# A change to a kernel

A Trainium2 kernel in raw Bass. Each change is traced through the code before it is run; then its result is given, and at the end why.

## The inputs

From the reference program:

~~~python
D_MODEL = 1024
BATCH = 1
SEQ = 512
DEPTH = 1
N_META = 16
HEAD_DIM = 64
SWA_Q_HEADS = D_MODEL // (2 * HEAD_DIM)
SWA_KV_HEADS = max(SWA_Q_HEADS // 4, 1)
SWA_GROUP = SWA_Q_HEADS // SWA_KV_HEADS
FOX_HEADS = D_MODEL // (2 * HEAD_DIM)
SWA_Q_W = SWA_Q_HEADS * HEAD_DIM
SWA_KV_W = SWA_KV_HEADS * HEAD_DIM
FOX_W = FOX_HEADS * HEAD_DIM
D_MIX = SWA_Q_W + FOX_W
OFF_QA = SWA_Q_W
OFF_KA = OFF_QA + SWA_KV_W
OFF_VA = OFF_KA + SWA_KV_W
OFF_QB = OFF_VA + FOX_W
OFF_KB = OFF_QB + FOX_W
OFF_VB = OFF_KB + FOX_W
D_PROJ = OFF_VB + FOX_HEADS
WINDOW = 128
BLOCK = 128
N_BUCKETS = 32
MAX_DISTANCE = 128
D_FF = -(-8 * D_MODEL // (3 * 256)) * 256
EPS = 1e-6
NEG_INF = -1e30
DEPTH_2 = 2
CONF_WIDTH = 512
CONF_KERNEL = 31
SC_WIDTH = 512
SC_KERNEL = 3
MLA_HEADS = 8
QK_NOPE = 64
QK_ROPE = 32
V_HEAD = 64
Q_LORA = 384
KV_LORA = 256
MLA_WIDTH = MLA_HEADS * V_HEAD
ROPE_THETA = 10000.0
Q_BLOCK = 128
N_BRANCH = 3
LN_EPS = 1e-5
RMS_EPS = 1e-6
ADA_SCALE = 0.5
def setup_inputs(seed=0):
    out = dict(first_inputs(seed))
    for name, value in second_inputs(seed + 1).items():
        if name != "x":
            out[name + "_2"] = value
    return out
def setup_inputs(seed=0):
    import zlib
    import numpy as np
    out = dict(_drawn_inputs(seed))
    spreads = {}
    factors = {'sinks': 8.0,
     'b_ada_2': 4.742,
     'conv_a_w_2': 3.335,
     'conv_a_b_2': 8.0,
     'ln_a_g_2': 8.0,
     'ln_a_b_2': 8.0,
     'w_a_out_2': 3.112,
     'q_norm_g_2': 8.0,
     'kv_norm_g_2': 8.0,
     'w_uq_2': 8.0,
     'w_ukv_2': 5.327,
     'w_c_out_2': 5.282}
    for name, (base, spread) in spreads.items():
        noise = np.random.default_rng([zlib.crc32(name.encode()), seed]).standard_normal(out[name].shape)
        drawn = base * np.exp(spread * noise) if base else spread * noise
        out[name] = __import__('jax').numpy.asarray(drawn.astype(out[name].dtype))
    for name, factor in factors.items():
        out[name] = (out[name] * factor).astype(out[name].dtype)
    return out
~~~

## The kernel

This version passes the check below. Parts that the changes do not touch are left out, as marked.

~~~python
import math
from contextlib import ExitStack
import numpy as np
import concourse.bass as bass
from concourse import mybir
ALU = mybir.AluOpType
ACT = mybir.ActivationFunctionType
AX = mybir.AxisListType
F32 = mybir.dt.float32
F32R = mybir.dt.float32r
I32 = mybir.dt.int32
P = 128
T = 512
NM = 16
D = 1024
KD = D // P
DH = 64
HEADS = 8
# ... lines 19 to 23 left out
KC = CA // P
# ... lines 25 to 36 left out
L_LAT, L_CG, L_UQ, L_UKV, L_A, L_B, L_M, L_WO = 0, 3, 5, 7, 8, 14, 22, 40
# ... lines 38 to 51 left out
class Tally:
# ... lines 53 to 56 left out
    def val(self, extra=0):
        return self.base + (self.n + extra)
class Fills:
    def __init__(self, base0=0, base1=0):
        self.f = [Tally(base0), Tally(base1)]
    def take(self, b):
        self.f[b].add()
        return self.f[b].val()
# ... lines 65 to 127 left out
def program(nc, a, out):
    ctx = ExitStack()
    with ctx:
# ... lines 131 to 165 left out
        rope_q = sb("rope_q", [P, T])
# ... lines 167 to 170 left out
        tmp = sb("tmp", [P, 2, T])
# ... lines 172 to 239 left out
        Q = sb("Q", [P, HEADS, T], offset=R0)
        K = sb("K", [P, HEADS, T])
        Vc = sb("Vc", [P, NB, T])
# ... lines 243 to 249 left out
        cg = sb("cg", [P, KC, T])
# ... lines 251 to 254 left out
        va = tmp[:, :, :].rearrange("p a n -> p (a n)")[:, 0:NM + T]
        lat = sb("lat", [P, 5, T], offset=o_ain)
        lat_h = sb("lat_h", [P, 5, T], F32R, offset=o_pc)
        lat_l = sb("lat_l", [P, 5, T], F32R)
# ... lines 259 to 269 left out
        m = sb("m", [P, KD, T], offset=o_m)
        assert at[0] <= o_yc
        gt = sb("gt", [P, 4, T], offset=R0)
        assert at[0] <= o_cacc
        gt2 = sb("gt2", [P, 4, T], offset=o_yb)
        ya_h = sb("ya_h", [P, KC, T], F32R, offset=o_cg)
        ya_l = sb("ya_l", [P, KC, T], F32R)
        ps = ctx.enter_context(nc.psum_tensor("ps", [P, 8 * T], F32))
        def bank(b, n=T, p0=0, p1=P, c0=0):
            return ps[p0:p1, b * T + c0:b * T + c0 + n]
        def vec(L, c):
# ... lines 281 to 286 stand in the diff
        meta_in = sem("meta_in")
        logits_full = sem("logits_full")
        logits_read = sem("logits_read")
        x_in = [sem(f"x_in{i}") for i in range(4)]
        w_landed = [sem(f"w_landed{i}") for i in range(NBUF)]
        w_hi_done = sem("w_hi_done")
        w_lo_done = sem("w_lo_done")
        tile_full = sem("tile_full")
        slot_done = sem("slot_done")
        bank_read = [sem("bank_read0"), sem("bank_read1")]
        sq_ready = sem("sq_ready")
# ... lines 298 to 396 left out
        def _(pool):
            pool.dma_start(ident[:, :], a["ident"]).then_inc(first_in, 16)
            pool.dma_start(vec1[:, :], a["vec1"]).then_inc(first_in, 16)
            for i, pad in enumerate((Vm[:, :], PTm[:, :, :], Ka[0][DH:P, :], Ka[1][0:DH, :], Kb[DH:P, :, :])):
# ... lines 401 to 404 left out
            for dst, src in ((mask, "mask"), (vec2, "vec2"), (ropec, "ropec"), (cum_tri, "cum_tri")):
                view = dst[:, :, :] if len(dst.shape) == 3 else dst[:, :]
# ... lines 407 to 410 left out
            def add_up(n, norm, tiles):
# ... lines 412 to 418 left out
                for j, (src, ready, count) in enumerate(tiles[2:]):
                    pool.wait_ge(ready, count)
                    pool.wait_ge(sq_added, n + (j + 2))
                    nc.gpsimd.tensor_tensor(acc[:, :], acc[:, :], src, ALU.add).then_inc(sq_added, 1)
            def squares(k0, n, ready):
                return [(sq[:, (k0 + j) % 2, :], sq_ready, ready + (j + 1)) for j in range(n)]
# ... lines 425 to 430 left out
            nc.gpsimd.memset(Qb[DH:P, :, :], 0.0).then_inc(rows_zero, 1)
            def skew(dst, c0, n):
                src = scratch[:, c0:c0 + P * (ROW - 1)].rearrange("h (p r) -> p h r", r=ROW - 1)[:, :, 0:n]
                pool.dma_start(dst, src).then_inc(bias_in, 16)
# ... lines 435 to 454 left out
            for L in range(LAYERS):
# ... lines 456 to 462 left out
                pool.sem_inc(pool_step, 1)
                nc.gpsimd.tensor_copy(K[DH:P, :, :], krope[DH:P, 0:1, :].to_broadcast([DH, HEADS, T])
                                      ).then_inc(kpe_spread, 1)
                pool.wait_ge(kpe_spread, L + 1)
                add_up(n + 5, norm + 2, [(cacc[:, j, :], conv_done, KC * L + (j + 1)) for j in range(KC)])
                add_up(n + (5 + KC), norm + 3, squares(0, KC, nsq + 5))
                add_up(n + (5 + 2 * KC), norm + 4,
                       [(h[:, j, :], bank_read[j % 2], FILL1[j % 2] + FILL2 * L + (FILL2 - 4 + j // 2 + 1))
                        for j in range(EARLY)])
                add_up(n + (5 + 2 * KC + EARLY), norm + 5, squares(0, KD - 1, nsq + (5 + KC)))
                pool.wait_ge(sum_full, norm + 6)
# ... lines 474 to 481 stand in the diff
            def mm3(o_, whi, wlo, xhi, xlo, start, stop):
                nc.tensor.matmul(o_, whi, xhi, start=start, stop=False)
                nc.tensor.matmul(o_, whi, xlo, start=False, stop=False)
                return nc.tensor.matmul(o_, wlo, xhi, start=False, stop=stop)
            def keep_busy(n, o_, cols=P):
                for _ in range(n):
                    nc.tensor.matmul(o_, ident[:, :], mask[:, 0:cols], start=True, stop=True)
            def split_ready(g, part=3):
                pe.wait_ge(w_lo_done, 4 * g + part + 1)
            def w(g, c0, n=P):
                return w_hi[:, g % NBUF, c0:c0 + n], w_lo[:, g % NBUF, c0:c0 + n]
            def pair_tile(g, j, fills, xwait=None, xh=Xh[:, :, :], xl=Xl[:, :, :]):
                wait_fill(fills, j)
                for k in range(KD):
                    if xwait is not None:
                        pe.wait_ge(*xwait(k))
                    whi, wlo = w(g, k * 2 * P + j * P)
                    last = mm3(bank(j), whi, wlo, xh[:, k, :], xl[:, k, :], k == 0, k == KD - 1)
# ... lines 500 to 523 left out
            def spread(n, b):
                pe.wait_ge(diag_done, n)
                for t in range(NB):
                    last = nc.tensor.matmul(bank(b, P, c0=P * t), ones[:, :], tmp[:, 1, t * P:(t + 1) * P],
# ... lines 528 to 537 left out
            def joined(k, half):
                c = slice(HALF * half, HALF * (half + 1))
                return Xh1[:, k, c], Xl1[:, k, c]
            def keys_tile(g, j, first_row):
                wait_fill(fills, j)
                for k in range(KD):
                    if k == 4:
                        bias_row(first_row)
                    whi, wlo = w(g, k * 2 * P + j * P)
                    for half in range(2):
                        last = mm3(bank(2 * j + half, HALF), whi, wlo, *joined(k, half), k == 0, k == KD - 1)
# ... lines 549 to 564 left out
            for k in range(KD):
                pe.wait_ge(lo_done, k + 1)
                split_ready(0, k // 2)
                for j in range(2):
                    whi, wlo = w(0, k * 2 * P + j * P)
                    for half in range(2):
                        last = mm3(bank(2 * j + half, HALF), whi, wlo, *joined(k, half), k == 0, k == KD - 1)
# ... lines 572 to 575 left out
            for half in range(2):
                for k in range(KD):
                    last = mm3(bank(B_O + half, HALF, 0, 8), wf_hi[:, k, :], wf_lo[:, k, :], *joined(k, half),
# ... lines 579 to 599 left out
            for b in range(2):
                pe.wait_ge(bank_read[b], fills.f[b].val())
            pe.wait_ge(v_read, 1)
            wait_fill(fills, 0)
            for g in (3, 4):
                split_ready(g)
                for t in range(NB):
                    for kk in range(4):
                        k = 4 * (g - 3) + kk
                        whi, wlo = w(g, kk * T, T)
                        c = slice(NM + t * P, NM + (t + 1) * P)
                        last = mm3(bank(2 + t), Xh1[:, k, c], Xl1[:, k, c],
                                   whi, wlo, k == 0, k == KD - 1)
                    if g == 4:
                        last.then_inc(tile_full, 1)
                for kk in range(4):
                    k = 4 * (g - 3) + kk
                    whi, wlo = w(g, kk * T, T)
                    last = mm3(bank(0, T, 0, NM), Xh1[:, k, 0:NM], Xl1[:, k, 0:NM], whi, wlo, k == 0, k == KD - 1)
# ... lines 619 to 676 left out
            def values(j):
# ... lines 678 to 682 left out
                cols = slice(P + DH * hd, P + DH * (hd + 1)) if hd < HEADS else slice(DH * e, DH * (e + 1))
                head = bank(B_O + hd // 2 % 2, T, DH * e, DH * (e + 1)).rearrange("p (b q) -> p b q", b=NB)
# ... lines 685 to 700 left out
            q2_fills = [fills.f[b].val(1) for b in range(2)]
            qa_fills = [fills.f[i % 2].val(2 + i // 2) for i in range(QA_TILES)]
            done = 0
            def dense(until):
                nonlocal done
                for i in range(done, until):
# ... lines 707 to 710 left out
                    if g < S_OF:
                        whi, wlo = w(g, k * 2 * P + j * P)
                        xh, xl = Xh1[:, k, NM:NM + T], Xl1[:, k, NM:NM + T]
                    else:
                        if tile == Q2_TILES + QA_TILES:
                            pe.wait_ge(o_lo, k + 1)
                        whi, wlo = w(g, k * T + j * P)
                        xh, xl = oh[k], ol[k]
                    last = mm3(bank(tile % 2), whi, wlo, xh, xl, k == 0, k == n - 1)
# ... lines 720 to 722 left out
            def window_step(k, tiles):
                pe.wait_ge(o_lo, 4 + k + 1)
                for j in tiles:
                    if k == 0 and j < 2:
                        wait_fill(fills, j)
                    whi, wlo = w(S_OW, k * T + j * P)
                    last = mm3(bank(j), whi, wlo, oh[4 + k], ol[4 + k], k == 0, k == 3)
# ... lines 730 to 735 left out
            for b in range(2):
                pe.wait_ge(bank_read[b], fills.f[b].val())
# ... lines 738 to 758 left out
            for j in range(4):
                pe.wait_ge(bank_read[j % 2], fills.f[j % 2].val(-1))
                fills.take(j % 2)
                for k in range(4):
                    whi, wlo = w(S_OW + 1, k * T + j * P)
                    last = mm3(bank(j), whi, wlo, oh[4 + k], ol[4 + k], k == 0, k == 3)
                last.then_inc(slot_done if j == 3 else tile_full, 1)
            def two_slots(g, ready, b0, norm=None):
                split_ready(g)
                for k in range(KD):
                    pe.wait_ge(lo_done, ready + k + 1)
                    if norm is not None and k == KD - 1:
                        token_sums(norm, (norm + 1) * KD, (), B_ST)
                    for i in range(4):
# ... lines 773 to 776 left out
                        whi, wlo = w(g + i // 2, k * 2 * P + i % 2 * P)
                        last = mm3(bank(b0 + i), whi, wlo, Xh[:, k, :], Xl[:, k, :], k == 0, k == KD - 1)
# ... lines 779 to 789 left out
            for g in range(S_GU + 2, S_DOWN):
                split_ready(g)
                for j in range(2):
                    pe.wait_ge(bank_read[j], fills.f[j].val(-1))
                    fills.take(j)
                    for k in range(KD):
                        whi, wlo = w(g, k * 2 * P + j * P)
                        last = mm3(bank(2 * ((g - S_GU) % 2) + j), whi, wlo, Xh[:, k, :], Xl[:, k, :],
                                   k == 0, k == KD - 1)
                    last.then_inc(tile_full if j == 0 else slot_done, 1)
            def down_bank(j):
                if j in (0, 2):
                    pe.wait_ge(bank_read[0], fills.f[0].val())
                if j == 1:
                    pe.wait_ge(bank_read[1], fills.f[1].val(-1))
                if j in (6, 3):
                    pe.wait_ge(bank_read[1], fills.f[1].val())
            def down_slot(q):
                g = S_DOWN + q
                split_ready(g)
                def product(kk, j):
                    r = 2 * (q % 2) + kk
                    whi, wlo = w(g, kk * D + j * P)
                    return mm3(bank(j), whi, wlo, act_h[:, r, :], act_l[:, r, :],
# ... lines 814 to 839 left out
            for L in range(LAYERS):
                fills = Fills(FILL1[0] + FILL2 * L, FILL1[1] + FILL2 * L)
                G = SLOTS1 + SLOTS2 * L
# ... lines 843 to 847 left out
                two_slots(G, split0, 2)
                split_ready(G + 2)
                for j in range(2):
                    fills.f[j].add(2)
                    for k in range(KD):
                        whi, wlo = w(G + 2, k * 2 * P + j * P)
                        last = mm3(bank(LAT_BANK[4 + j]), whi, wlo, Xh[:, k, :], Xl[:, k, :], k == 0, k == KD - 1)
                    last.then_inc(tile_full if j == 0 else slot_done, 1)
                    if j == 0:
                        sums(nsum, nadd + 3)
                pair_slot(G + L_CG, fills)
                sums(nsum + 1, nadd + 5)
                pair_slot(G + (L_CG + 1), fills)
                for s in range(2):
                    g = G + (L_UQ + s)
                    split_ready(g)
# ... lines 864 to 893 stand in the diff
                        if j == 0:
                            split_ready(G + (L_A + i))
                        pair_tile(G + (L_A + i), j, fills).then_inc(tile_full if j == 0 else slot_done, 1)
                for hd in range(HEADS):
                    for b in range(NB):
                        if hd:
                            pe.wait_ge(pt2_done, U0 + (NB * (hd - 1) + b + 1))
                        nc.tensor.matmul(bank(2 + b, P * (b + 1)), Q[:, hd, b * P:(b + 1) * P],
                                         K[:, hd, 0:P * (b + 1)], start=True, stop=True).then_inc(s2_full, 1)
                    half_slot(hd, 0)
                    for b in range(NB):
# ... lines 905 to 908 left out
                        last.then_inc(t2_full, 1)
                    half_slot(hd, 1)
                    pe.wait_ge(pt2_done, U0 + NB * (hd + 1))
                    if hd and hd % 2 == 0:
                        pe.wait_ge(t_ready, split0 + (KD + 5 + hd // 2))
                    for b in range(NB):
                        for k in range(b + 1):
                            last = nc.tensor.matmul(bank(B_O, P, DH * (hd % 2), DH * (hd % 2 + 1), c0=P * b),
                                                    Vc[:, k, DH * hd:DH * (hd + 1)],
                                                    PTc[:, P * (tri(b) + k):P * (tri(b) + k + 1)],
                                                    start=k == 0, stop=k == b)
# ... lines 920 to 934 stand in the diff
                        s = L_M + 6 * br + 3 * half
                        pair_slot(G + s, fills)
                        pair_slot(G + (s + 1), fills)
                        y_slot(s + 2, yh, yl, KD + 5 + KC * (br + 1))
                for s in range(4):
                    pair_slot(G + (L_M + 12 + s), fills)
# ... lines 941 to 947 stand in the diff
                    for j in range(2):
                        wait_fill(fills, j)
                        for k in range(KD):
                            if s == 0 and j == 0:
                                pe.wait_ge(lo_done, split0 + (KD + 5 + 3 * KC + k + 1))
                            if 2 * s + j == EARLY and k == KD - 3:
                                sums(nsum + 4, nadd + (5 + 2 * KC + EARLY))
                            whi, wlo = w(g, k * 2 * P + j * P)
                            last = mm3(bank(j), whi, wlo, Xh[:, k, :], Xl[:, k, :], k == 0, k == KD - 1)
                        last.then_inc(tile_full if j == 0 else slot_done, 1)
                def block_sums(b, src, start, stop=False):
# ... lines 959 to 963 left out
                pe.wait_ge(bank_read[0], fills.f[0].val())
# ... lines 965 to 968 left out
                pe.wait_ge(bank_read[1], fills.f[1].val())
# ... lines 970 to 972 left out
                for i in range(2):
                    pe.wait_ge(diag_done, SPREADS1 + 2 * L + i + 1)
                    for t in range(NB):
                        last = nc.tensor.matmul(bank(B_O + i, P, c0=P * t), ones[:, :], tmp[:, i, t * P:(t + 1) * P],
# ... lines 977 to 982 left out
        def _(sc):
            def act_(o_, i_, f, **kw):
                return nc.scalar.activation(o_, i_, f, **kw)
            def slot_hi(g, part=None):
# ... lines 987 to 992 left out
                last = act_(w_hi[:, g % NBUF, c], w_raw[:, g % NBUF, c], ACT.Copy)
# ... lines 994 to 1001 left out
            def hi(dst, n, k, src=None):
                sc.wait_ge(t_ready, n + 1)
                act_(dst, tmp[:, k % 2, :] if src is None else src, ACT.Copy).then_inc(hi_done, 1)
            def full(tf, g, last):
                if last:
                    sc.wait_ge(slot_done, g + 1)
                else:
                    tf.add()
                    sc.wait_ge(tile_full, tf.val())
# ... lines 1011 to 1016 left out
            def bias_row(hd):
                sc.wait_ge(brow_full, hd + 1)
                act_(brow[:, hd, 0:ROW_W], bank(4, ROW_W), ACT.Copy)
                act_(brow[:, hd, ROW_W:ROW], bank(5, ROW_M), ACT.Copy).then_inc(brow_done, 1)
# ... lines 1021 to 1025 left out
            for j in range(KD):
                sc.wait_ge(x_in[j // 2], 16)
                square(h[:, j, :], j, j)
                if j == 1:
                    sc.wait_ge(meta_in, 32)
                    act_(sqm[:, :, :], metaT[:, :, :], ACT.Square, scale=D ** -0.5).then_inc(meta_sq, 1)
                    act_(wf_hi[:, :, :], wf[:, :, :], ACT.Copy).then_inc(wf_ready, 1)
# ... lines 1033 to 1043 left out
            full(tf, 0, False)
            sc.wait_ge(pads_zero, 5)
            for kv in range(2):
                r = slice(DH * kv, DH * (kv + 1))
                act_(Ka[kv][r, 0:HALF], bank(0, HALF, DH * kv, DH * (kv + 1)), ACT.Copy)
                last = act_(Ka[kv][r, HALF:2 * HALF], bank(1, HALF, DH * kv, DH * (kv + 1)), ACT.Copy)
            last.then_inc(bank_read[0], 1)
            full(tf, 0, True)
            act_(va[:, 0:HALF], bank(2, HALF), ACT.Copy).then_inc(bank_read[1], 1)
            act_(va[:, HALF:2 * HALF], bank(3, HALF), ACT.Copy).then_inc(va_copied, 1)
            slot_hi(2)
            sc.wait_ge(logits_full, 1)
            act_(cum[:, 0:HALF], bank(B_O, HALF, 0, 8), ACT.Copy)
            act_(cum[:, HALF:2 * HALF], bank(B_ST, HALF, 0, 8), ACT.Copy).then_inc(logits_read, 1)
            def keys_read(s, j):
                full(tf, s, j == 1)
                for e in range(2):
                    hd = 4 * (s - 1) + 2 * j + e
                    for half in range(2):
                        last = act_(Kb[0:DH, hd, HALF * half:HALF * (half + 1)],
                                    bank(2 * j + half, HALF, DH * e, DH * (e + 1)), ACT.Copy)
# ... lines 1065 to 1087 left out
            act_(rope_q[:, :], sq[:, 0, :], ACT.Sin).then_inc(rope_done, 1)
            tf.add(NB)
            sc.wait_ge(slot_done, 5)
            act_(Vm[0:NM, P:P + T], bank(0, T, 0, NM), ACT.Copy).then_inc(bank_read[0], 1)
            def queries_read(hd0, b):
                for e in range(2):
                    last = act_(Qb[0:DH, hd0 + e, :], bank(b, T, DH * e, DH * (e + 1)), ACT.Copy, scale=-0.125)
# ... lines 1095 to 1097 left out
            for j in range(2):
                full(tf, 5, j == 1)
# ... lines 1100 to 1114 left out
            def turned_copy(j):
# ... lines 1116 to 1120 left out
                act_(PT[:, j % 2, 0:n], ps[:, c + 2 * P:c + 2 * P + n], ACT.Copy)
                act_(PTm[0:NM, j % 2, :], ps[0:NM, c:c + 2 * P], ACT.Copy).then_inc(pt_done, 1)
            def out_hi(i):
# ... lines 1124 to 1126 left out
                act_(oh[i], bank(B_O + i % 2), ACT.Copy).then_inc(o_hi, 1)
            def dense_read(t):
                last = t % 2 == 1 if t < Q2_TILES + QA_TILES else (t - Q2_TILES - QA_TILES) % 4 == 3
                g = S_Q2 + t // 2 if t < Q2_TILES + QA_TILES else S_OF + (t - Q2_TILES - QA_TILES) // 4
                full(tf, g, last)
                if t < Q2_TILES:
                    queries_read(4 + 2 * t, t % 2)
                elif t < Q2_TILES + QA_TILES:
                    act_(Qa[:, t - Q2_TILES, :], bank(t % 2), ACT.Copy, scale=-0.125).then_inc(bank_read[t % 2], 1)
                else:
                    act_(y1[:, t - Q2_TILES - QA_TILES, :], bank(t % 2), ACT.Copy).then_inc(bank_read[t % 2], 1)
# ... lines 1138 to 1152 left out
            for s in range(S_OW, S_GU):
                for j in range(4):
                    full(tf, s, j == 3)
# ... lines 1156 to 1171 left out
            act_(R[:, :], bank(B_O), ACT.Copy).then_inc(r_copied, 1)
            sc.wait_ge(c_in, 16)
            act_(cact[:, :], cact[:, :], ACT.Silu).then_inc(cact_done, 1)
            def down_hi(q):
                if q >= 2:
                    sc.wait_ge(slot_done, q + (S_DOWN - 1))
                for kk in range(2):
                    act_(act_h[:, 2 * (q % 2) + kk, :], act[:, 2 * q + kk, :], ACT.Copy).then_inc(ah_done, 1)
            f0, f1 = FILL1[0] - KF, FILL1[1] - KF
            for t in range(KF):
# ... lines 1182 to 1185 left out
                act_(sgate[:, t % 2, :], tmp[:, t % 2, :], ACT.Silu).then_inc(sgate_done, 1)
# ... lines 1187 to 1195 left out
            for j in range(KD):
                full(tf, SLOTS1 - 1, j == KD - 1)
# ... lines 1198 to 1208 left out
            for L in range(LAYERS):
                G = SLOTS1 + SLOTS2 * L
# ... lines 1211 to 1215 left out
                def next_hi(s):
                    slot_hi(G + s)
                if L:
                    next_hi(1)
                for j in range(KD):
                    hi(Xh[:, j, :], split0 + j, j, Xf[:, j, :])
                next_hi(2)
                for k in range(5):
                    if k == 4:
                        next_hi(L_CG)
                        next_hi(L_CG + 1)
                    full(tf, G + k // 2, k % 2 == 1)
# ... lines 1228 to 1240 stand in the diff
                next_hi(L_CG + 2)
                for j in range(2):
                    full(tf, G + (L_CG + 1), j == 1)
                    act_(cg[:, 2 + j, :], bank(j), ACT.Silu).then_inc(bank_read[j], 1)
                for s in range(2):
                    next_hi(L_UQ + s + 1)
                    tf.add(3)
                next_hi(L_UKV + 1)
# ... lines 1249 to 1260 stand in the diff
                        return
                    if i >= 4:
                        full(tf, G + (L_A + i), j == 1)
                        act_(ag[:, 2 * (i - 4) + j, :], bank(j), ACT.Silu).then_inc(bank_read[j], 1)
                    elif j == 0:
                        full(tf, G + (L_A + i), False)
                        if i:
                            sc.wait_ge(bank_read[1], b1 + (13 + i))
                        act_(sig, bank(0), ACT.Sigmoid).then_inc(bank_read[0], 1)
                for hd in range(HEADS):
                    if hd < 6:
                        next_hi(L_A + hd + 1)
# ... lines 1273 to 1278 left out
                    for b in range(NB):
# ... lines 1280 to 1282 left out
                        act_(PTc[:, P * tri(b):P * tri(b + 1)], bank(2 + b, P * (b + 1)), ACT.Copy
                             ).then_inc(pt2_done, 1)
                    a_tile(hd, 1)
                    if hd and hd % 2 == 0:
                        i = hd // 2 - 1
                        hi(yc_h[:, i, :], split0 + (KD + 5 + i), KD + 5 + i)
                hi(yc_h[:, 3, :], split0 + (KD + 8), KD + 8)
                for s in range(8):
                    next_hi(L_B + s + 1)
                    full(tf, G + (L_B + s), False)
                    sc.wait_ge(bank_read[1], b1 + (L_BANK1 + s - 1))
                    act_(btmp[:, s % 2, :], bank(0), ACT.Copy if s < 4 else ACT.Silu).then_inc(bank_read[0], 1)
# ... lines 1295 to 1308 stand in the diff
                for br in range(2):
# ... lines 1310 to 1326 stand in the diff
                                 bias=vec(L, V_LAB + t)).then_inc(ya_act, 1)
                    if s == 2:
                        for t in range(KC):
                            hi(ya_h[:, t, :], split0 + (KD + 13 + t), KD + 13 + t)
                for s in range(2):
                    next_hi(L_M + 17 + s)
                    tf.add(3)
                    for j in range(4 * s, 4 * s + 4):
                        sc.wait_ge(t_ready, split0 + (KD + 17 + j + 1))
                        act_(Xh[:, j, :], m[:, j, :], ACT.Copy).then_inc(hi_done, 1)
                act_(warm[:, :], eps[:, 0:1], ACT.Sqrt)
# ... lines 1338 to 1343 left out
                for s in range(4):
                    next_hi(L_WO + s + 1)
# ... lines 1346 to 1357 left out
        def _(ve):
            own = Chain(ve, dve_own)
            def tt(o_, a_, b_, op):
                return nc.vector.tensor_tensor(o_, a_, b_, op)
# ... lines 1362 to 1373 left out
            def rest(n, k, xh, xl, src=None):
                ve.wait_ge(hi_done, n + 1)
                tt(xl, tmp[:, k % 2, :] if src is None else src, xh, ALU.subtract).then_inc(lo_done, 1)
            def split(items, n0, k0):
                for i, (pre, _, _) in enumerate(items):
                    if not (isinstance(n0, int) and n0 + i < 2):
                        ve.wait_ge(lo_done, n0 + (i - 1))
                    pre(tmp[:, (k0 + i) % 2, :]).then_inc(t_ready, 1)
# ... lines 1382 to 1393 left out
            def full(tf, g, last):
                if last:
                    ve.wait_ge(slot_done, g + 1)
                else:
                    tf.add()
                    ve.wait_ge(tile_full, tf.val())
# ... lines 1400 to 1405 left out
            def token_roots(norm):
                ve.wait_ge(rt_done, norm + 1)
                own.link(nc.vector.reciprocal(ri[:, :], rs[:, :]))
                for t in range(NB):
                    last = ts(tmp[:, 1, t * P:(t + 1) * P], ident[:, :], ri[:, t:t + 1], None, ALU.mult)
# ... lines 1411 to 1492 left out
            own.link(ts(rope_q[:, :], rope_q[:, :], ropec[:, 3:4], None, ALU.mult))
            nc.vector.memset(rope_q[0:DH, :], 1.0).then_inc(ada_done, 1)
# ... lines 1495 to 1543 left out
            for s in range(S_OW, S_GU):
                for j in range(4):
                    full(tf, s, j == 3)
# ... lines 1547 to 1564 left out
            for j in range(KD):
                own.link(stt(tmp[:, j % 2, :], y1[:, j, :], vec1[:, KD + j:KD + j + 1], bank(5), ALU.mult, ALU.mult))
                tt(h[:, j, :], h[:, j, :], tmp[:, j % 2, :], ALU.add).then_inc(t_ready, 1)
# ... lines 1568 to 1578 left out
            def ada_column(t, half, par, prod):
                ve.wait_ge(adaw_in[par], 16 * half + 16)
# ... lines 1581 to 1590 left out
            for t in range(KF):
                full(tf, S_GU + t, False)
                b = 2 * (t % 2)
                tt(tmp[:, t % 2, :], bank(b), R[:, :], ALU.mult).then_inc(bank_read[0], 1)
# ... lines 1595 to 1641 left out
            for j in range(KD):
                if j >= KD - 2:
                    ve.wait_ge(down_read, j - (KD - 3))
                own.link(tt(tmp[:, j % 2, :], y[:, j, :], bank(1), ALU.mult))
                own.link(tt(h[:, j, :], h[:, j, :], tmp[:, j % 2, :], ALU.add))
# ... lines 1647 to 1654 left out
            for L in range(LAYERS):
                own = Chain(ve, dve_own, OWN1 + OWN2 * L)
                tf = Tally(TF1 + TF2 * L)
                G = SLOTS1 + SLOTS2 * L
# ... lines 1659 to 1661 left out
                def next_lo(s):
                    slot_lo(G + s)
                def ada_col(c):
                    return ada[:, bass.ds(24 * L + c, 1)]
                for s in range(1, 3):
                    next_lo(s + 1)
                tf.add(3)
                ve.wait_ge(slot_done, G + 3)
                tt(krope[64:96, 0, :], bank(B_O, T, 64, 96), rope_q[64:96, :], ALU.mult)
                tt(krope[64:96, 1, :], bank(B_O, T, 96, P), rope_q[96:P, :], ALU.mult).then_inc(bank_read[1], 1)
                bf.f[0].add(3)
                bf.f[1].add(3)
                ve.wait_ge(bank_read[1], bf.f[1].val())
                own.link(tt(krope[64:96, 0, :], krope[64:96, 0, :], krope[64:96, 1, :], ALU.add))
                ts(krope[64:96, 0, :], krope[64:96, 0, :], -MLA_SCALE, None, ALU.mult).then_inc(kpe_done, 1)
                def latents(norm, j0, j1, g0):
                    inv_root(norm)
                    split([((lambda o_, j=j: stt(o_, lat[:, j, :], vec(L, g0 + j - j0), R[:, :], ALU.mult, ALU.mult)),
                            lat_h[:, j, :], lat_l[:, j, :]) for j in range(j0, j1)], split0 + (KD + j0), KD + j0)
                next_lo(L_CG + 1)
                latents(nsum, 0, 3, V_QG)
                latents(nsum + 1, 3, 5, V_KG)
                next_lo(L_CG + 2)
                tf.add(2)
                bf.f[0].add(2)
                bf.f[1].add(2)
                for s in range(2):
# ... lines 1689 to 1695 stand in the diff
                bf.f[0].add(4)
                bf.f[1].add(4)
                U0 = NB * HEADS * L
                nc.vector.memset(ain[:, :, 0:TAPS - 1], 0.0)
                def max2(hd, b):
                    n = P * (b + 1)
                    ve.wait_ge(consts_in, 16 * N_CONST)
                    ve.wait_ge(s2_full, U0 + (NB * hd + b + 1))
                    ve.sem_inc(scores_seen, 1)
                    nc.vector.tensor_tensor_reduce(bank(2 + b, n), bank(2 + b, n), mask[:, NM + 384 - P * b:NM + 384 + P],
                                                   1.0, 3e38, ALU.add, ALU.min, nmax[:, b:b + 1]).then_inc(max2_done, 1)
                def norm2(hd, b):
                    p = Pc[:, P * tri(b):P * tri(b + 1)]
                    ve.wait_ge(exp2_done, U0 + (NB * hd + b + 1))
                    own.link(nc.vector.reciprocal(rinv[:, b:b + 1], rsum[:, b:b + 1]))
                    ts(p, p, rinv[:, b:b + 1], None, ALU.mult).then_inc(p2_done, 1)
                def gate_c(i):
                    ve.wait_ge(pv2_done, HEADS * L + 2 * (i + 1))
                    split([((lambda o_: tt(o_, bank(B_O), cg[:, i, :], ALU.mult)), yc_h[:, i, :], yc_l[:, i, :])],
                          split0 + (KD + 5 + i), KD + 5 + i)
                for hd in range(HEADS):
                    if hd < 6:
                        next_lo(L_A + hd + 1)
                    max2(hd, 0)
                    for b in range(NB):
# ... lines 1721 to 1726 stand in the diff
                        bf.take(1)
                        ve.wait_ge(bank_read[0], bf.take(0))
                        tt(ain[:, hd, TAPS - 1:TAPS - 1 + T], sig, bank(1), ALU.mult).then_inc(bank_read[1], 1)
                    elif hd < 6:
# ... lines 1731 to 1738 stand in the diff
                def conv_taps(n):
                    for t, k in taps[:n]:
                        src = ain[:, t, k:k + T]
                        if k == 0:
                            ins = ts(cacc[:, t, :], src, vec(L, V_CAW + TAPS * t), vec(L, V_CAB + t), ALU.mult, ALU.add)
                        else:
                            own.need(tap_marks[t])
                            ins = stt(cacc[:, t, :], src, vec(L, V_CAW + TAPS * t + k), cacc[:, t, :],
                                      ALU.mult, ALU.add)
                        if k == TAPS - 1:
                            ins.then_inc(conv_done, 1)
# ... lines 1750 to 1753 left out
                for s in range(8):
                    next_lo(L_B + s + 1)
# ... lines 1756 to 1758 left out
                    ve.wait_ge(slot_done, G + (L_B + s + 1))
                    if s < 4:
                        tt(bx[:, s, CB - 1:CB - 1 + T], btmp[:, s % 2, :], bank(1), ALU.mult).then_inc(bank_read[1], 1)
                    else:
                        i, c, gb = s - 4, btmp[:, 2, :], btmp[:, 3, :]
                        tt(gb, btmp[:, s % 2, :], bank(1), ALU.mult).then_inc(bank_read[1], 1)
                        if i == 0:
                            ve.wait_ge(bank_read[1], bf.f[1].val())
# ... lines 1767 to 1770 left out
                        tt(tmp[:, (KD + 9 + i) % 2, :], c, gb, ALU.mult).then_inc(t_ready, 1)
                        if i:
                            rest(split0 + (KD + 8 + i), KD + 8 + i, yb_h[:, i - 1, :], yb_l[:, i - 1, :])
                    conv_taps(8 if s < 4 else 6)
                rest(split0 + (KD + 12), KD + 12, yb_h[:, 3, :], yb_l[:, 3, :])
                def merge_tiles(s, half, g_, br):
                    sums_at = []
                    for j in range(4):
                        full(tf, G + s, j == 3)
                        mj = m[:, 4 * half + j, :]
                        bf.take(j % 2)
                        if br == 1 and j >= 2:
                            own.need(sums_at[j - 2])
# ... lines 1784 to 1792 stand in the diff
                                ins.then_inc(t_ready, 1)
                                if 4 * half + j:
                                    m_rest(4 * half + j - 1)
                            else:
                                sums_at.append(own.mark(ins))
                def m_rest(j):
                    rest(split0 + (KD + 17 + j), 0, Xh[:, j, :], Xl[:, j, :], src=m[:, j, :])
                for br in range(2):
                    for half in range(2):
                        s = L_M + 6 * br + 3 * half
                        for e in range(2):
                            next_lo(s + e + 1)
                            conv_taps(9 if e == 0 else 8)
                            tf.add(1)
                            bf.take(0)
                            bf.take(1)
                        next_lo(s + 3)
# ... lines 1810 to 1816 stand in the diff
                    if s == 0:
                        ve.wait_ge(sum_full, nsum + 3)
                        for t in range(KC):
                            stt(cacc[:, t, :], bank(B_ST), -1.0 / CA, cacc[:, t, :], ALU.mult, ALU.add
                                ).then_inc(zc_ready, 1)
                        ve.wait_ge(zc_ready, (KC + EARLY) * L + KC)
# ... lines 1823 to 1828 stand in the diff
                        def gated(o_, t):
                            ve.wait_ge(ya_act, KC * L + (t + 1))
                            return tt(o_, cacc[:, t, :], ag[:, t, :], ALU.mult)
                        split([((lambda o_, t=t: gated(o_, t)), ya_h[:, t, :], ya_l[:, t, :]) for t in range(KC)],
                              split0 + (KD + 13), KD + 13)
                for half in range(2):
                    next_lo(L_M + 17 + half)
                    merge_tiles(L_M + 16 + half, half, (gt, gt2)[half], 2)
                m_rest(KD - 1)
                for s in range(4):
                    next_lo(L_WO + s + 1)
                    for j in range(2):
# ... lines 1841 to 1849 left out
                        full(tf, G + (L_WO + s), j == 1)
# ... lines 1851 to 1854 left out
                        if jj == EARLY + 1:
                            for b in range(2):
                                ve.wait_ge(bank_read[b], bf.f[b].val())
                            tt(R[:, :], h[:, jj - 1, :], h[:, jj, :], ALU.add).then_inc(mean_added, 1)
                        if jj == EARLY + 2:
                            ve.wait_ge(bank_read[j], bf.f[j].val())
# ... lines 1861 to 1864 left out
                for t in range(NB):
                    last = ts(tmp[:, 0, t * P:(t + 1) * P], ident[:, :], delta[:, t:t + 1], None, ALU.mult)
# ... lines 1867 to 1872 left out
                for t in range(NB):
                    last = ts(tmp[:, 1, t * P:(t + 1) * P], ident[:, :], ri[:, t:t + 1], None, ALU.mult)
# ... lines 1875 to 1899 left out
def _constants():
# ... lines 1901 to 1906 left out
    c["outside"] = np.full((1, 8), -BIG, f)
# ... lines 1908 to 1931 left out
def _stream(x):
# ... lines 1933 to 1947 left out
    heads = [np.concatenate([r(DH * i, DH), r(DH * (4 + i), DH)]) for i in range(4)]
# ... lines 1949 to 1951 left out
    for r0 in (0, 512):
        for half in range(2):
            rows4(w_out[rows], r0, r(512 * half, 512))
# ... lines 1955 to 1959 left out
    for l in range(LAYERS):
# ... lines 1961 to 1976 left out
        nope = [_tile(ukv, np.concatenate([r(256 * i, DH), r(256 * i + 128, DH)])) for i in range(4)]
        v = _tile(ukv, np.concatenate([r(128 * hd + DH, DH) for hd in range(8)]))
# ... lines 1979 to 1987 left out
        def g_slot(br, i):
            pair(w, r(ml + D * br + 256 * i), r(ml + D * br + 256 * i + 128))
        def y_slot(name, half):
            slots.append(_slot([_tile(np.asarray(x[name])[l], r(512 * half, 512))]))
        for br, name in ((2, "w_c_out_2"), (1, "w_b_out_2")):
            for half in range(2):
                g_slot(br, 2 * half)
                g_slot(br, 2 * half + 1)
                y_slot(name, half)
        for i in range(4):
            g_slot(0, i)
        for half in range(2):
            y_slot("w_a_out_2", half)
# ... lines 2001 to 2041 left out
~~~

## The check

Each version is built for the chip and then run in the instruction-level simulator with its race detector on. The run must end, and the outputs must be finite and agree with the reference within bounds. A version can fail by a data race, a semaphore race, a deadlock, NaN or inf, wrong values, a read of memory that it has not written, or a refusal by the build. The simulator fills memory that was never written with NaN and refuses most reads of bytes that still belong to an earlier tile.

## Change 1, to the kernel above

~~~diff
--- before.py
+++ after.py
@@ -281,6 +281,7 @@
             return vec2[:, bass.ds(L, 1), c]
         B_O, B_ST = 6, 7
         LAT_BANK = (2, 3, 4, 5, 0, 6)
+        VC_BANK = (4, 5, 0, 1)
         consts_in = sem("consts_in")
         tables_in = sem("tables_in")
         first_in = sem("first_in")
@@ -474,8 +475,8 @@
                 pool.sem_inc(sq_added, 1)
         @block.tensor
         def _(pe):
-            def wait_fill(fills, b):
-                v = fills.f[b].val()
+            def wait_fill(fills, b, lag=0):
+                v = fills.f[b].val(-lag)
                 if not (isinstance(v, int) and v == 0):
                     pe.wait_ge(bank_read[b], v)
                 fills.take(b)
@@ -864,30 +865,30 @@
                     if s == 0:
                         pe.wait_ge(lo_done, split0 + (KD + 3))
                     for j in range(4):
-                        wait_fill(fills, j % 2)
+                        wait_fill(fills, j % 2, 0 if s == 0 and j < 2 else 1)
                         for k in range(3):
                             whi, wlo = w(g, k * 4 * P + j * P)
-                            last = mm3(bank(j % 2), whi, wlo, lat_h[:, k, :], lat_l[:, k, :], k == 0, k == 2)
+                            last = mm3(bank(j), whi, wlo, lat_h[:, k, :], lat_l[:, k, :], k == 0, k == 2)
                         last.then_inc(slot_done if j == 3 else tile_full, 1)
                 g = G + L_UKV
                 split_ready(g)
                 pe.wait_ge(lo_done, split0 + (KD + 5))
                 for j in range(4):
-                    wait_fill(fills, j % 2)
+                    wait_fill(fills, j % 2, 1)
                     for k in range(2):
                         whi, wlo = w(g, k * 4 * P + j * P)
-                        last = mm3(bank(j % 2), whi, wlo, lat_h[:, 3 + k, :], lat_l[:, 3 + k, :], k == 0, k == 1)
+                        last = mm3(bank(j), whi, wlo, lat_h[:, 3 + k, :], lat_l[:, 3 + k, :], k == 0, k == 1)
                     last.then_inc(tile_full, 1)
                 for t in range(NB):
-                    wait_fill(fills, t % 2)
+                    wait_fill(fills, t % 2, 1)
                     for k in range(2):
                         whi, wlo = w(g, D + k * T, T)
-                        last = mm3(bank(t % 2), lat_h[:, 3 + k, t * P:(t + 1) * P], lat_l[:, 3 + k, t * P:(t + 1) * P],
+                        last = mm3(bank(VC_BANK[t]), lat_h[:, 3 + k, t * P:(t + 1) * P], lat_l[:, 3 + k, t * P:(t + 1) * P],
                                    whi, wlo, k == 0, k == 1)
                     last.then_inc(slot_done if t == NB - 1 else tile_full, 1)
                 U0 = NB * HEADS * L
                 for b in range(2):
-                    pe.wait_ge(bank_read[b], fills.f[b].val())
+                    pe.wait_ge(bank_read[b], fills.f[b].val(-1))
                 pe.wait_ge(kpe_spread, L + 1)
                 def half_slot(i, j):
                     if i < 6:
@@ -920,15 +921,15 @@
                     last.then_inc(pv2_done, 1)
                 for s in range(L_B, L_M):
                     pair_slot(G + s, fills)
-                def y_slot(s, yh, yl, ready):
+                def y_slot(s, yh, yl, ready, follows=False):
                     split_ready(G + s)
                     for j in range(4):
-                        wait_fill(fills, j % 2)
+                        wait_fill(fills, j % 2, 1 if follows or j >= 2 else 0)
                         for k in range(KC):
                             if j == 0:
                                 pe.wait_ge(lo_done, split0 + (ready - KC + 1 + k))
                             whi, wlo = w(G + s, k * 4 * P + j * P)
-                            last = mm3(bank(j % 2), whi, wlo, yh[:, k, :], yl[:, k, :], k == 0, k == KC - 1)
+                            last = mm3(bank(j), whi, wlo, yh[:, k, :], yl[:, k, :], k == 0, k == KC - 1)
                         last.then_inc(slot_done if j == 3 else tile_full, 1)
                 for br, (yh, yl) in enumerate(((yc_h, yc_l), (yb_h, yb_l))):
                     for half in range(2):
@@ -941,7 +942,7 @@
                     if s < 2:
                         sums(nsum + (2 + s), nadd + (5 + KC * (s + 1)))
                 for s in range(2):
-                    y_slot(L_M + 16 + s, ya_h, ya_l, KD + 5 + 3 * KC)
+                    y_slot(L_M + 16 + s, ya_h, ya_l, KD + 5 + 3 * KC, s == 1)
                 for s in range(4):
                     g = G + (L_WO + s)
                     split_ready(g)
@@ -1228,13 +1229,14 @@
                     square(bank(LAT_BANK[k]), nadd + k, k, 3 * P if k < 3 else 2 * P)
                     act_(lat[:, k, :], bank(LAT_BANK[k]), ACT.Copy).then_inc(bank_read[k % 2], 1)
                 root(nsum)
+                full(tf, G + L_CG, False)
+                act_(cg[:, 0, :], bank(0), ACT.Silu).then_inc(bank_read[0], 1)
                 for j in range(3):
                     hi(lat_h[:, j, :], split0 + (KD + j), KD + j)
                 sc.wait_ge(kpe_done, L + 1)
                 act_(krope[96:P, 0, :], krope[64:96, 0, :], ACT.Copy).then_inc(kpe_both, 1)
-                for j in range(2):
-                    full(tf, G + L_CG, j == 1)
-                    act_(cg[:, j, :], bank(j), ACT.Silu).then_inc(bank_read[j], 1)
+                full(tf, G + L_CG, True)
+                act_(cg[:, 1, :], bank(1), ACT.Silu).then_inc(bank_read[1], 1)
                 root(nsum + 1)
                 for j in range(3, 5):
                     hi(lat_h[:, j, :], split0 + (KD + j), KD + j)
@@ -1249,12 +1251,12 @@
                 for j in range(4):
                     full(tf, G + L_UKV, False)
                     for e in range(2):
-                        last = act_(K[0:DH, 2 * j + e, :], bank(j % 2, T, DH * e, DH * (e + 1)), ACT.Copy,
+                        last = act_(K[0:DH, 2 * j + e, :], bank(j, T, DH * e, DH * (e + 1)), ACT.Copy,
                                     scale=-MLA_SCALE)
                     last.then_inc(bank_read[j % 2], 1)
                 for t in range(NB):
                     full(tf, G + L_UKV, t == NB - 1)
-                    act_(Vc[:, t, :], bank(t % 2), ACT.Copy).then_inc(bank_read[t % 2], 1)
+                    act_(Vc[:, t, :], bank(VC_BANK[t]), ACT.Copy).then_inc(bank_read[t % 2], 1)
                 U0 = NB * HEADS * L
                 def a_tile(i, j):
                     if i >= 6:
@@ -1295,14 +1297,15 @@
                     if s >= 5:
                         hi(yb_h[:, s - 5, :], split0 + (KD + 9 + s - 5), KD + 9 + s - 5)
                 hi(yb_h[:, 3, :], split0 + (KD + 12), KD + 12)
-                for j in range(KD):
+                def scale_h(j):
                     if L == 0:
                         act_(h[:, j, :], h[:, j, :], ACT.Copy, scale=DEEPNORM_ALPHA).then_inc(h_scaled, 1)
                     else:
                         act_(h[:, j, :], h[:, j, :], ACT.Identity, scale=lnp[:, 2, j:j + 1], bias=lnp[:, 3, j:j + 1]
                              ).then_inc(h_scaled, 1)
-                def gates(s, dst, q0):
-                    next_hi(s + 1)
+                def gates(s, dst, q0, ahead=False):
+                    if not ahead:
+                        next_hi(s + 1)
                     for j in range(2):
                         full(tf, G + s, j == 1)
                         act_(dst[:, q0 + j, :], bank(j), ACT.Sigmoid).then_inc(bank_read[j], 1)
@@ -1310,17 +1313,20 @@
                     for half in range(2):
                         s = L_M + 6 * br + 3 * half
                         gates(s, gt, 0)
+                        scale_h(4 * br + 2 * half)
                         gates(s + 1, gt, 2)
+                        scale_h(4 * br + 2 * half + 1)
                         next_hi(s + 3)
                         tf.add(3)
                 for s in range(4):
-                    gates(L_M + 12 + s, gt if s < 2 else gt2, 2 * (s % 2))
+                    gates(L_M + 12 + s, gt if s < 2 else gt2, 2 * (s % 2), s == 2)
                     if s == 0:
                         for t in range(KC):
                             sc.wait_ge(zc_ready, (KC + EARLY) * L + (t + 1))
                             square(cacc[:, t, :], nadd + (5 + KC + t), t, CA)
                     if s == 1:
                         root(nsum + 3, 1)
+                        next_hi(L_M + 15)
                         for t in range(KC):
                             sc.wait_ge(ln_mid, KC * L + (t + 1))
                             act_(cacc[:, t, :], cacc[:, t, :], ACT.Silu, scale=vec(L, V_LAG + t),
@@ -1689,7 +1695,7 @@
                     next_lo(L_UQ + s + 1)
                     for j in range(4):
                         full(tf, G + (L_UQ + s), j == 3)
-                        tt(Q[:, 4 * s + j, :], bank(j % 2), rope_q[:, :], ALU.mult).then_inc(bank_read[j % 2], 1)
+                        tt(Q[:, 4 * s + j, :], bank(j), rope_q[:, :], ALU.mult).then_inc(bank_read[j % 2], 1)
                         bf.take(j % 2)
                 next_lo(L_UKV + 1)
                 tf.add(7)
@@ -1721,6 +1727,8 @@
                         if b + 1 < NB:
                             max2(hd, b + 1)
                         norm2(hd, b)
+                    if hd and hd % 2 == 0:
+                        gate_c(hd // 2 - 1)
                     if hd < 4:
                         tf.add(1)
                         ve.wait_ge(slot_done, G + (L_A + hd + 1))
@@ -1731,8 +1739,6 @@
                         tf.add(1)
                         bf.take(0)
                         bf.take(1)
-                    if hd and hd % 2 == 0:
-                        gate_c(hd // 2 - 1)
                 gate_c(3)
                 taps = [(t0 + e, k) for t0 in range(0, KC, 2) for k in range(TAPS) for e in range(2)]
                 tap_marks = {}
@@ -1784,9 +1790,9 @@
                         if br == 2 and j >= 2:
                             ve.wait_ge(t_ready, split0 + (KD + 17 + 4 * half + j - 1))
                         if br == 0:
-                            tt(mj, g_[:, j, :], bank(j % 2), ALU.mult).then_inc(bank_read[j % 2], 1)
+                            tt(mj, g_[:, j, :], bank(j), ALU.mult).then_inc(bank_read[j % 2], 1)
                         else:
-                            tt(tmp[:, j % 2, :], g_[:, j, :], bank(j % 2), ALU.mult).then_inc(bank_read[j % 2], 1)
+                            tt(tmp[:, j % 2, :], g_[:, j, :], bank(j), ALU.mult).then_inc(bank_read[j % 2], 1)
                             ve.wait_ge(bank_read[j % 2], bf.f[j % 2].val())
                             ins = tt(mj, mj, tmp[:, j % 2, :], ALU.add)
                             if br == 2:
@@ -1810,7 +1816,8 @@
                         merge_tiles(s + 2, half, gt, br)
                 assert not taps
                 for s in range(4):
-                    next_lo(L_M + 13 + s)
+                    if s != 2:
+                        next_lo(L_M + 13 + s)
                     tf.add(1)
                     bf.take(0)
                     bf.take(1)
@@ -1823,6 +1830,7 @@
                         ve.sem_inc(rt_done, 1)
                     if s == 1:
                         inv_root(nsum + 3)
+                        next_lo(L_M + 15)
                         for t in range(KC):
                             tt(cacc[:, t, :], cacc[:, t, :], R[:, :], ALU.mult).then_inc(ln_mid, 1)
                     if s == 2:
~~~

### Trace

1. The diff in order, without judgement.
 - `VC_BANK = (4, 5, 0, 1)` is new. `wait_fill` gets `lag`: it waits `bank_read[b] >= val(-lag)`, then takes the fill.
 - PE, UQ slots and UKV keys: tile j moves from bank j%2 to bank j. Lag is 1 everywhere except UQ s=0, j<2.
 - PE, UKV values: banks 4, 5, 0, 1, lag 1. The wait before scores becomes `val(-1)`.
 - PE `y_slot`: banks 0 to 3, lag 1 for j>=2 or `follows`.
 - ACT: the `cg[:, 0]` read moves ahead of the `lat_h` splits. K and Vc read the new banks.
 - ACT: the eight h scalings become `scale_h`, spread over the gates. `next_hi(L_M + 15)` moves into s==1.
 - DVE: Q and merge read bank(j), `gate_c` moves ahead of the gate tile work, and `next_lo(L_M + 15)` moves into s==1.

2. UQ waits. Let parity 0 have F fills before UQ. s=0 j=0 waits F, so everything earlier has been read. s=0 j=2 (bank 2) has val F+1 and waits F. The lat tile that used bank 2 is covered. s=1 j=0 (bank 0) has val F+2 and waits F+1, the read of s=0 j=0. s=1 j=2 (bank 2) waits F+2, the read of s=0 j=2. Every increment from F+1 on comes from DVE's `tt(Q[...], bank(j), ...)` in j order. Parity 1 is alike. Inside UQ the lag is exact.

3. UQ to UKV, where the reader changes. DVE makes F+3 (s=1 j=0) and F+4 (s=1 j=2, bank 2). UKV key j=0 goes to bank 0 with val F+4 and waits F+3. Only DVE can have supplied that, so bank 0 is free. PE then increments `tile_full`, and the reader of this tile is ACT: `act_(K[0:DH, 2 * j + e, :], bank(j, ...))` then `.then_inc(bank_read[j % 2], 1)`.
 Does anything order ACT's increment after DVE's read of bank 2? ACT did `tf.add(3)` for each UQ slot and waits only on `full(tf, G + L_UKV, False)`, a PE count. PE reached that tile on F+3, without DVE's F+4.

4. UKV key j=2 goes to bank 2 with val F+5 and waits F+4. Two sets of increments meet it: DVE's two (s=1 j=0 and j=2), or DVE's s=1 j=0 plus ACT's key j=0. In the second case PE starts writing bank 2 while DVE may still have to read Q tile 6 from it. Key j=3 on bank 3 has the same pattern with `bank_read[1]`, against DVE's s=1 j=3.

5. Can another wait close it?
 - `split_ready(G + L_UKV)` needs the low split of slot 7. DVE issues it as `next_lo(L_UQ + s + 1)` at s=1, ahead of the s=1 reads, so it says nothing about them.
 - `lo_done >= split0 + KD + 5` belongs to the latents, earlier still.
 - `kpe_spread` is waited for later and comes from Pool.
 - ACT's `next_hi(L_UKV + 1)` precedes the K reads. The body of `slot_hi` is partly left out. The matching DVE `next_lo(L_UKV + 1)` comes after the Q reads, but the high part precedes the low part, so ACT would not wait on that. Buffer reuse could ask for `slot_done` of an earlier slot. PE gives UQ s=1 its `slot_done` after j=3, which needs only the s=0 j=3 read.
 - UKV j=1 waits on parity 1 for DVE's s=1 j=1 read, which precedes s=1 j=2.
 No printed line closes it. The engines are independent instruction streams, as the Trainium skill's "Trainium Architecture — The Big Picture" says, so DVE's queue order does not bind ACT. In the old code the strict F+4 before key j=0 required DVE's read before ACT could contribute, so the ambiguity is new.

6. UKV values. t=0 (bank 4) has val F+6 and waits F+5; t=2 (bank 0) has val F+7 and waits F+6. ACT's reads are in order: t=2's count is F+4 UQ/earlier reads plus keys j=0 and j=2. ACT has made at most three of these by then (t=0 included), so a missing DVE increment could again be masked by t=0, though bank 0 itself was read by ACT at key j=0 before j=2. The score wait `val(-1)` is F+7 of F+8, leaving out t=2, bank 0, and scores use banks 2 to 5. The bank choice is sound; the counts inherit the same mixture.

7. cg move. DVE waits `bank_read[1]` for its krope product. Only `cg[:, 0]`, parity 0, moves, and cg 1 still follows `sc.wait_ge(kpe_done, L + 1)`. PE's CG fills are strict. Closed.

8. `y_slot`. For branches 0 and 1, j<2 is strict, so all ACT gate reads are in before. j=2 may lack only DVE's own j=0 read. The next `pair_slot` fills through strict `wait_fill` calls as far as the printed uses show. The final pair uses `s == 1` as `follows`, and both slots are read by DVE alone. Each of merge's waits on `bf.f[j % 2].val()` is met by its own increment. Closed.

9. Weight order. ACT runs next_hi 13, 14, 15 (in s==1), 16; s=2 skips. DVE runs next_lo 13, 14, 15, 16 with s=2 skipped. Neither drops a slot. ACT issues 15 before waiting on `ln_mid`, so DVE's `next_lo(15)` before writing `ln_mid` does not form a cycle.

10. `scale_h` arguments are 0,1 / 2,3 / 4,5 / 6,7, all eight in order. The waiters on `h_scaled` are left out. The writes still precede the WO tiles on ACT.

11. `gate_c` at hd=2 waits for 2 products, already issued by PE in heads 0 and 1. Its `rest` needs ACT's `hi` after `a_tile(2, 1)`. For hd 2, `half_slot(2, 1)` needs only the previous head's reads of bank 1. For hd 4, ACT itself reads. PE waits `t_ready` only after both halves. No cycle appears.

12. Weighing. The one fault is at the join of UQ and UKV: `bank_read[0] >= F+4` (and the parity 1 twin) can be met by unordered DVE and ACT increments. The ambiguous wait comes before the bank 2 write that it guards, and it exists on every schedule; the overlap of PE's write with DVE's read is only possible on some. The forecast is therefore a semaphore race, with a data race on PSUM bank 2 as the near alternative. The remaining places look ordered.

Verdict before the run: it fails with a semaphore race (chance of passing: 13 in 100).

### Result

The version failed with a semaphore race.

~~~text
SemaphoreRace: Activation (I-10191) increments semaphore 117:bank_read0 from 48 to 49 and is not ordered after PE (I-4429)'s wait for it >= 48, which can be met by DVE (I-12544) (incremented it to 48) and also by this update: on hardware the wait may pass after either.
~~~

## Trying a fix

Step 4 found this. In the message, 48 is F+4: PE's wait before UKV key j=2, met by DVE's read of bank 2, while Activation's 48 to 49 is key j=0's read. Parity 1 repeats it. Strict waits for keys j<2 put both DVE reads before any Activation increment.

~~~diff
--- before.py
+++ after.py
@@ -875,5 +875,5 @@
                 pe.wait_ge(lo_done, split0 + (KD + 5))
                 for j in range(4):
-                    wait_fill(fills, j % 2, 1)
+                    wait_fill(fills, j % 2, 1 if j >= 2 else 0)
                     for k in range(2):
                         whi, wlo = w(g, k * 4 * P + j * P)
~~~

Key j=0 now waits F+4, all from DVE; Activation's F+5 follows through tile_full, so the lagging wait of key j=2 can no longer count it. Key j=1 does the same on parity 1. Later keys and values are read by Activation alone. DVE's Q reads need nothing from the UKV tiles, so no cycle arises. The counts stay unchanged. The remaining risk is a second fault that the first hid, perhaps in left-out lines. Chance of passing: 85 in 100.

The patched version passed the check.

The pass shows that the strict waits remove the reported race and that no further fault appears in the simulator. It settles nothing about a chip. "48 is F+4" cannot be recounted from the printed lines, since `FILL1` is left out and the message names its instructions only by id. The pass bears it out: the patch changes nothing but the waits of the first two key tiles, and the reported race is gone. "Can no longer count it" means that Activation's increment can no longer stand in for DVE's; it may still come before key j=2's wait, which DVE's increments have met by then. "before any Activation increment" holds only for the UKV increments: Activation's latent and `cg` reads come earlier. The patch cures the fault by giving up the lag of two key tiles; the rest of the change stays.

## Why change 1 failed

The rule behind the message, for increments of 1 as here: an increment that a wait did not count must be ordered after the wait, or after the increments that the wait counted. Activation's read of key j=0 was ordered after neither. Before the change, `wait_fill` asked for the full `val()`, so on each parity every read that DVE owed came before the first key tile of that parity.

On a chip (not run) PE may write bank 2 while DVE still reads Q tile 6. The Trainium skill's PSUM page says such an overlap raises `PSUM_COLLISION` and can give wrong data.

The trace in hindsight. Steps 3 to 5 decided it. Recounted: F fills before UQ and four in UQ give key j=0 val F+4 less 1, and key j=2 val F+5 less 1; if 48 is F+4, F is 44. Step 5 rested partly on the left-out body of `slot_hi`; the message confirms that nothing there orders the pair. The mixed counts that step 6 names go with the same repair: in the patched version all of DVE's UQ increments precede ACT's UKV ones on each parity. The passing result also leaves steps 7 to 11 without a reported fault.

To carry over. When waits on a counting semaphore are loosened by one because tiles gain more banks, check each point where the reading engine changes: one cure, as here, is to let the first tile handed to the new reader on each semaphore still wait for every increment that the old reader owes.
